# A change to a kernel

A Trainium2 kernel in raw Bass. Each change is traced through the code before it is run; then its result is given, and at the end why.

## The inputs

From the reference program:

~~~python
D_MODEL = 1024
BATCH = 1
SEQ = 1024
DEPTH = 1
PLE_DIM = 256
RWKV_WIDTH = 512
RWKV_HEAD = 64
RWKV_HEADS = RWKV_WIDTH // RWKV_HEAD
DECAY_LORA = 64
AAA_LORA = 64
GATE_LORA = 128
GMLP_WIDTH = D_MODEL - RWKV_WIDTH
GMLP_HEADS = 8
GMLP_HEAD = GMLP_WIDTH // GMLP_HEADS
CHUNK = 128
D_FF = 2816
RMS_EPS = 1e-6
LN_EPS = 1e-5
GN_EPS = 64e-5
RWKV_COLS = 3 * RWKV_WIDTH + DECAY_LORA + AAA_LORA + GATE_LORA
IN_COLS = RWKV_COLS + 2 * GMLP_WIDTH
RWKV_SPLITS = (RWKV_WIDTH, 2 * RWKV_WIDTH, 3 * RWKV_WIDTH,
               3 * RWKV_WIDTH + DECAY_LORA, 3 * RWKV_WIDTH + DECAY_LORA + AAA_LORA)
kernel_name = 'hybrid_rwkv7_chunked_gmlp_macaron_ple'
~~~

The reference program's inputs, by name, type and shape:

~~~text
x: float32 [1, 1024, 1024]
p: float32 [1, 1, 1024, 256]
norm_ffn1: float32 [1, 1024]
ffn1_w1: float32 [1, 1024, 2816]
ffn1_w3: float32 [1, 1024, 2816]
ffn1_w2: float32 [1, 2816, 1024]
norm_mix: float32 [1, 1024]
w_in: float32 [1, 1024, 2816]
shift_mu: float32 [1, 1792]
rwkv_w0: float32 [1, 512]
rwkv_w_decay: float32 [1, 64, 512]
rwkv_a0: float32 [1, 512]
rwkv_w_aaa: float32 [1, 64, 512]
rwkv_w_gate: float32 [1, 128, 512]
rwkv_k_k: float32 [1, 512]
rwkv_k_a: float32 [1, 512]
rwkv_r_k: float32 [1, 8, 64]
rwkv_gn_g: float32 [1, 512]
rwkv_gn_b: float32 [1, 512]
sgu_ln_g: float32 [1, 512]
sgu_ln_b: float32 [1, 512]
sgu_w_s: float32 [1, 8, 128, 128]
sgu_b_s: float32 [1, 8, 128]
w_out: float32 [1, 1024, 1024]
norm_ffn2: float32 [1, 1024]
ffn2_w1: float32 [1, 1024, 2816]
ffn2_w3: float32 [1, 1024, 2816]
ffn2_w2: float32 [1, 2816, 1024]
norm_ple: float32 [1, 1024]
w_ple_gate: float32 [1, 1024, 1024]
w_ple: float32 [1, 256, 1024]
norm_final: float32 [1024]
~~~

## The kernel

This version passes the check below. Parts that the changes do not touch are left out, as marked.

~~~python
from contextlib import ExitStack
import numpy as np
import concourse.bass as bass
from concourse import mybir
F32 = mybir.dt.float32
F32R = mybir.dt.float32r
U32 = mybir.dt.uint32
ALU = mybir.AluOpType
ACT = mybir.ActivationFunctionType
AX_X = mybir.AxisListType.X
P = 128
NB = 512
# ... lines 13 to 18 left out
    def __init__(self, name, iters, body, first_unit, ring, start, raw_ring, unit=UNIT):
        self.name, self.iters, self.body, self.first = name, iters, body, first_unit
# ... lines 21 to 30 left out
def build(nc, io, out):
    x, p = io["x"], io["p"]
    T, D = x.shape[1], x.shape[2]
    F = io["ffn1_w1"].shape[2]
    KD = D // P
    HALVES = T // NB
    TT = T // P
# ... lines 38 to 40 left out
    IN_COLS = io["w_in"].shape[2]
    assert D == UNIT and HALVES == 2 and FT % 2 == 0 and IN_COLS % (2 * P) == 0
    stages, unit = {}, 0
    for name, iters, body, ring, start, raw_ring, width in (
        ("ffn1", FT // 2, 6, SPLIT_SLOTS, 0, RAW_SLOTS, UNIT),
        ("w_in", IN_COLS // P // 2, 2, 2, 0, 2, UNIT),
        ("w_out", KD // 2, 2, 2, 0, 2, UNIT),
        ("ffn2", FT // 2, 6, SPLIT_SLOTS, 2, RAW_SLOTS, UNIT),
        ("gate", KD // 2, 2, 2, 2, 2, UNIT + KP * P),
# ... lines 50 to 52 left out
    G = RWKV_HEADS = io["rwkv_r_k"].shape[1]
    HD = io["rwkv_r_k"].shape[2]
    RW = RWKV_HEADS * HD
    KR = RW // P
    C = P
    CHUNKS = T // C
    SHIFTED = io["shift_mu"].shape[1] // P
    ZT = IN_COLS // P
# ... lines 61 to 63 left out
    with ExitStack() as ctx:
# ... lines 65 to 70 left out
        hT = sb("hT", [P, KD, T])
        aH_at = here()
        aH = sb("aH", [P, KD, T], F32R)
# ... lines 74 to 84 left out
        VECTORS = {}
        n_rows = 0
# ... lines 87 to 91 left out
        vecs = sb("vecs", [P, n_rows])
        inv_width = sb("inv_width", [P, 1])
        zero = sb("zero", [P, 1])
        neg_half = sb("neg_half", [P, 1])
        rms_eps = sb("rms_eps", [P, 1])
        psum = ctx.enter_context(nc.psum_tensor("psum", [P, 8, NB], F32))
        sq_at = here()
        sq = sb("sq", [P, 4, NB])
# ... lines 100 to 119 left out
        spaces = [[hid_at, nc.sbuf_usable_end],
                  [wH_at + 2 * UNIT * 4, wH_at + 6 * UNIT * 4],
                  [wL_at + 2 * UNIT * 4, wL_at + 6 * UNIT * 4],
                  [sq_at, sq_at + 8 * NB * 4],
                  [aH_at, aH_at + KD * T * 4],
                  [raw_at, raw_at + UNIT * 4]]
        used = [(a + 31) // 32 * 32 for a, _ in spaces]
        placed = {}
        def over(name, shape, dt=F32, space=None):
            size = int(np.prod(shape[1:])) * (1 if dt == mybir.dt.uint8 else 4)
            size = (size + 31) // 32 * 32
            for n in (range(len(spaces)) if space is None else space):
                if used[n] + size <= spaces[n][1]:
                    at = used[n]
                    used[n] += size
                    placed[name] = at
                    return nc.alloc_sbuf_tensor_at(name, shape, dt, offset=at)
            raise AssertionError(f"no room for {name}: {[(b - u) for (a, b), u in zip(spaces, used)]}")
        def within(name, shape, other, offset):
# ... lines 139 to 146 stand in the diff
            w_gate = over("w_gate", [P, RW], F32, CONST)
            w0_rows = over("w0_rows", [P, RW], F32, CONST)
# ... lines 149 to 153 left out
            b_s = over("b_s", [P, KR, P], F32, CONST)
# ... lines 155 to 167 stand in the diff
            e_neg = over("e_neg", [P, KR, C], F32, WORK)
# ... lines 169 to 179 left out
            gv = over("gv", [P, RW], F32, WORK)
# ... lines 181 to 187 stand in the diff
            xq = over("xq", [P, G, 2, C], F32, WORK)
            mq = over("mq", [P, G, 2, C], F32, WORK)
            xT = over("xT", [P, G, C], F32, WORK)
            yb = over("yb", [P, G, C], F32, WORK)
# ... lines 192 to 202 stand in the diff
            vn = over("vn", [P, NB], F32, WORK)
            mixed = over("mixed", [P, KR, C], F32, WORK)
            decay_sums = shape_masks[:, 0:2 * C]
# ... lines 206 to 214 left out
        w_free = sem("w_free")
        const_ready = sem("const_ready")
        made = sem("made")
        x_ready = [sem(f"x_ready{i}") for i in range(TT // 2)]
        x_turned = sem("x_turned")
        vecs_turned = sem("vecs_turned")
        vecs_ready = sem("vecs_ready")
        x_used_act = sem("x_used_act")
        x_used_dve = sem("x_used_dve")
        tiles = HALVES * KD
        SUMMED_BY_POOL = ("ffn1", "mix", "ple")
        NORM_PER = dict(squared=tiles, summed=tiles, spread=HALVES, rooted=HALVES, inverted=HALVES,
                        high=tiles, ready=tiles)
        norm = {k: sem(f"norm_{k}") for k in NORM_PER}
# ... lines 229 to 232 left out
        def in_norm(name, k, count):
            order = SUMMED_BY_POOL if k in ("squared", "summed") else NORMS
            return order.index(name) * NORM_PER[k] + count
# ... lines 236 to 242 left out
        fin = {k: sem(f"result_{k}") for k in ("turned", "copied", "stored0", "stored1", "stored2", "stored3")}
# ... lines 244 to 250 stand in the diff
            mix_consts = sem("mix_consts")
            mix_made = sem("mix_made")
            ws_turned = sem("ws_turned")
            ws_placed = sem("ws_placed")
# ... lines 255 to 258 left out
            w_out_added = sem("w_out_added")
            zout_free = sem("zout_free")
            z_scratch = nc.dram_tensor("z_scratch", (ZT * P, T + 1), F32, kind="Internal").ap()
# ... lines 262 to 273 left out
            def at(name, c, k=None):
                n = PER[name]
                return (c + 2) * n + (n if k is None else k)
# ... lines 277 to 286 left out
        def _(sp):
            def tile_source(s, i, j):
                if s.name in io_w:
# ... lines 290 to 293 left out
# ... lines 294 to 310 stand in the diff
                with sp.Fori(0, s.iters) as i:
# ... lines 312 to 330 left out
        def _(pool):
# ... lines 332 to 351 left out
                            pool.tensor_copy(sums[:, h, :], sq[:, n % 4, :]).then_inc(norm["summed"], 1)
# ... lines 353 to 378 left out
            def wide(name, k=KR):
                v = VECTORS[name]
                return vecs[:, v:v + k].unsqueeze(2).to_broadcast([P, k, C])
            def pool_lora(c):
# ... lines 383 to 402 stand in the diff
                pool.wait_ge(ev["a_ready"], at("a_ready", c))
# ... lines 404 to 409 left out
# ... lines 410 to 415 stand in the diff
# ... lines 416 to 420 left out
            def pool_tail(c, par):
                pool.wait_ge(ev["var"], at("var", c))
                pool.tensor_tensor(var[:], var[:], neg_half[:].to_broadcast([P, G]), ALU.pow).then_inc(ev["y_rs"], 1)
                pool.wait_ge(ev["y_rs"], at("y_rs", c))
                pool.tensor_tensor(heads(yc[:]), heads(yc[:]), head_wide(var[:]), ALU.mult).then_inc(ev["y_fin"], 1)
                for k, (op, other) in enumerate(((ALU.mult, gn_g), (ALU.add, gn_b), (ALU.add, bv),
                                                 (ALU.mult, g_nat[par]))):
                    pool.wait_ge(ev["y_fin"], at("y_fin", c, k + 1))
                    pool.tensor_tensor(yc[:], yc[:], other[:], op).then_inc(ev["y_fin"], 1)
            def pool_rest(c, par, first, last):
# ... lines 431 to 443 left out
                pool.tensor_tensor(heads(bv[:]), heads(v_nat[:]), head_wide(bonus[:, par, :]),
                                   ALU.mult).then_inc(ev["bv"], 1)
                if not last:
# ... lines 447 to 465 stand in the diff
# ... lines 466 to 477 left out
                for j in range(ahead):
# ... lines 479 to 484 stand in the diff
# ... lines 485 to 491 left out
        def _(pe):
# ... lines 493 to 497 left out
# ... lines 498 to 504 stand in the diff
                for t in range(h * (TT // 2), (h + 1) * (TT // 2)):
                    if t % 2 == 0:
                        pe.wait_ge(x_ready[t // 2], 16)
                    for q in range(2):
                        if t >= 2:
                            pe.wait_ge(x_used_dve if q == 0 else x_used_act, t - 1)
                        for k in range(4):
                            m = pe.transpose(psum[:, 4 + 2 * (t % 2) + q, k * P:(k + 1) * P],
                                             xs[:, t, (4 * q + k) * P:(4 * q + k + 1) * P], ident[:])
# ... lines 514 to 520 stand in the diff
                    s = ffn["ffn1" if name == "mix" else "ffn2"]
                    pe.wait_ge(s["added"], 4 + FT // 2 * 2 * KD)
                if name == "ffn2":
                    pe.wait_ge(tile_summed, in_tiles(name, tiles))
                else:
                    pe.wait_ge(norm["summed"], in_norm(name, "summed", (h + 1) * KD))
                pe.matmul(psum[:, 4 + h, :], inv_width[:].to_broadcast([P, P]), sums[:, h, :],
                          start=True, stop=True).then_inc(norm["spread"], 1)
            def ready(name, h, k):
                pe.wait_ge(norm["ready"], in_norm(name, "ready", h * KD + k + 1))
            def ffn_products(name, st):
# ... lines 532 to 534 left out
                def group(i, first):
                    for f in range(2):
                        for h in range(HALVES):
                            for w in range(2):
# ... lines 539 to 544 left out
                                for k in range(KD):
                                    if first and f == 0 and w == 0:
                                        ready(name, h, k)
                                    m = products(psum[:, bank, :], st.split_at(u) + k * P,
                                                 aH[:, k, half(h)], aL[:, k, half(h)],
# ... lines 550 to 557 stand in the diff
# ... lines 558 to 604 left out
                pe.wait_ge(tile_summed, in_tiles("final", tiles - (2 if h == 0 else 0)))
# ... lines 606 to 622 left out
            def w_in_products(st):
                pe.sem_inc(win["copied"], 4)
                def group(i, first):
                    for j in range(2):
                        pe.wait_ge(w_split, i * 2 + (st.first + j + 1 + RAW_SLOTS))
                        for h in range(HALVES):
                            n = 2 * j + h
                            pe.wait_ge(win["copied"], i * 4 + (n + 1))
                            for k in range(KD):
                                if first and j == 0:
                                    ready("mix", h, k)
                                m = products(psum[:, n, :], st.split_at(j) + k * P, aH[:, k, half(h)],
                                             aL[:, k, half(h)], k == 0, k == KD - 1)
                            m.then_inc(win["done"], 1)
                            if first and j == 0:
                                spread_sums("mix", h)
                group(0, True)
                with pe.Fori(1, st.iters) as i:
                    group(i, False)
# ... lines 642 to 648 stand in the diff
                            if first and j == 0:
                                pe.wait_ge(y_split, h * KD + k + 1)
# ... lines 651 to 656 stand in the diff
                turn_p()
                group(st.iters - 1, False, True)
            def turn_spatial():
                pe.wait_ge(mix_consts, 16 * MIX_CONSTS)
                for h in range(8):
                    m = pe.transpose(psum[:, 4 + h // 4, (h % 4) * P:(h % 4 + 1) * P], ws_rows[:, h, :], ident[:])
                    if h % 4 == 3:
                        m.then_inc(ws_turned, 1)
# ... lines 665 to 670 left out
            def mm(out, lhsT, rhs, start=True, stop=True):
# ... lines 672 to 679 stand in the diff
# ... lines 680 to 684 left out
# ... lines 685 to 721 stand in the diff
                        m = mm(psum[:, 6, 2 * k:2 * k + 2], rkT[:, k, :], rk_heads[:, k, :])
                    m.then_inc(ev["bonus_raw"], 1)
            def pe_turn_y(c):
                pe.wait_ge(ev["y_fin"], at("y_fin", c))
                for k in range(KR):
                    m = pe.transpose(psum[:, 4, k * P:(k + 1) * P], yc[:, k * P:(k + 1) * P], ident[:])
                m.then_inc(ev["y_turned"], 1)
# ... lines 729 to 835 left out
            def pe_outputs_start(pr):
# ... lines 837 to 843 left out
                for h in range(G):
# ... lines 845 to 861 stand in the diff
            pe_mix()
            w_out_products(stages["w_out"])
            ffn_products("ffn2", stages["ffn2"])
# ... lines 865 to 867 left out
        def _(act):
# ... lines 869 to 900 stand in the diff
            def hidden(name, st):
                s = ffn[name]
                def group(i, first):
                    for f in range(2):
                        for h in range(HALVES):
                            n = 2 * f + h
                            if first and f == 0:
                                root(name, h)
                            act.wait_ge(s["scaled"], i * 4 + (n + 1))
                            act.activation(silu[:, h, :], silu[:, h, :], ACT.Silu).then_inc(s["silued"], 1)
                            act.wait_ge(s["product"], i * 4 + (n + 1))
                            act.activation(hidH[:, f, half(h)], hid[:, h, :], ACT.Copy).then_inc(s["high"], 1)
# ... lines 913 to 928 left out
                def group(i, first):
                    for m in range(4):
                        if first and m < 2:
                            root("ple", m)
                        act.wait_ge(gate["scaled"], i * 4 + (m + 1))
                        act.activation(silu[:, m % 2, :], silu[:, m % 2, :],
                                       ACT.Sigmoid).then_inc(gate["sigmoid"], 1)
# ... lines 936 to 954 left out
            def store_z(st):
# ... lines 956 to 958 left out
                with act.Fori(0, st.iters) as i:
                    for j in range(2):
                        act.wait_ge(z_stored[j], i * 16 + 16)
                        act.sem_inc(zout_free, 1)
                        act.wait_ge(win["copied"], i * 4 + (4 + 2 * j + 2))
# ... lines 964 to 974 stand in the diff
# ... lines 975 to 1007 left out
            def act_place_y(c):
                act.wait_ge(ev["y_turned"], at("y_turned", c))
                act.activation(y_out[:, 0:KR, bass.ds(c * C, C)],
                               psum[:, 4, :].rearrange("p (k c) -> p k c", c=P),
                               ACT.Copy).then_inc(ev["y_placed"], 1)
# ... lines 1013 to 1017 left out
            def act_copy_nat(c):
                for n, (bank, dst) in enumerate(((2, b_nat), (3, k_nat), (0, v_nat))):
# ... lines 1020 to 1022 left out
                    if n == 2:
                        act.wait_ge(ev["y_raw"], at("y_raw", c - 1))
                        act.wait_ge(ev["bv"], at("bv", c - 1))
                    act.activation(dst[:], psum[:, bank, :], ACT.Copy).then_inc(ev["nat_copied"], 1)
            def act_rest(c, par, first, last):
# ... lines 1028 to 1033 stand in the diff
                act.wait_ge(ev["gmk"], at("gmk", c))
                act.activation(by_parity(gv[:]), parities(6), ACT.Copy).then_inc(ev["gmk_copied"], 1)
# ... lines 1036 to 1053 left out
                act.wait_ge(ev["yc"], at("yc", c))
                act.activation(ysq[:], yc[:], ACT.Square).then_inc(ev["ysq"], 1)
            def act_mix():
# ... lines 1057 to 1075 stand in the diff
            g = VECTORS["norm_ffn1"]
            for h in range(HALVES):
# ... lines 1078 to 1085 stand in the diff
            load_mix_consts()
# ... lines 1087 to 1091 left out
            split_p()
# ... lines 1093 to 1099 stand in the diff
                highs("ple", VECTORS["norm_ple"], h, after_adds("ffn2", st_ffn2))
# ... lines 1101 to 1109 left out
        def _(dve):
            def half(h):
                return slice(h * NB, (h + 1) * NB)
# ... lines 1113 to 1178 left out
            def scale_z(st):
                def group(i, first):
                    for j in range(2):
                        dve.wait_ge(zout_free, i * 2 + (j + 1))
                        for h in range(HALVES):
                            n = 2 * j + h
                            dve.wait_ge(win["done"], i * 4 + (n + 1))
                            if h == 1:
                                dve.sem_inc(w_free, 1)
                            if first and j == 0:
                                invert("mix", h)
                            dve.tensor_tensor(zout[:, j, 1 + h * NB:1 + (h + 1) * NB], psum[:, n, :],
                                              rs[:, h, :], ALU.mult).then_inc(win["copied"], 1)
                group(0, True)
                with dve.Fori(1, st.iters) as i:
                    group(i, False)
            def split_p():
                for t in range(TT):
                    dve.wait_ge(pT["high"], t + 1)
                    dve.tensor_tensor(pTL[:, :, t * P:(t + 1) * P],
                                      psum[:, 6 + t % 2, 0:PLE].rearrange("p (k c) -> p k c", c=P),
                                      pTH[:, :, t * P:(t + 1) * P].bitcast(F32), ALU.subtract).then_inc(pT["ready"], 1)
            def gate_adds(st):
                def group(i, first, last):
# ... lines 1203 to 1238 left out
            def place_spatial():
                for g in range(2):
                    dve.wait_ge(ws_turned, g + 1)
                    dve.tensor_tensor(wsT[:, 4 * g:4 * g + 4, :],
# ... lines 1243 to 1256 stand in the diff
                    dve.wait_ge(ev["v_stats"], at("v_stats", c))
# ... lines 1258 to 1270 stand in the diff
                    dve.wait_ge(ev["exps"], at("exps", c, 3))
                    dve.tensor_tensor(prT[par][:, :, 1, :], rz, e_in[:], ALU.mult).then_inc(ev["pr_ready"], 1)
# ... lines 1273 to 1291 stand in the diff
# ... lines 1292 to 1342 left out
                dve.tensor_scalar(mean[:], mean[:], 1.0 / HD, None, ALU.mult).then_inc(ev["mean"], 1)
# ... lines 1344 to 1354 left out
            def dve_variance(c):
                dve.wait_ge(ev["ysq"], at("ysq", c))
                dve.tensor_reduce(var[:], ysq[:].rearrange("p (h d) -> p h d", d=HD), AX_X, ALU.add
                                  ).then_inc(ev["var"], 1)
                dve.wait_ge(ev["var"], at("var", c, 1))
# ... lines 1360 to 1390 stand in the diff
                split_p()
# ... lines 1392 to 1402 stand in the diff
            hidden_and_adds("ffn1", stages["ffn1"], "mix")
            scale_z(stages["w_in"])
            place_spatial()
            dve_mix()
            add_w_out(stages["w_out"])
            hidden_and_adds("ffn2", stages["ffn2"], "ple")
# ... lines 1409 to 1414 left out
def shape_constants(P=128, levels=6):
# ... lines 1416 to 1427 left out
def kernel(**inputs):
# ... lines 1429 to 1433 left out
    for name in _INS:
        a = np.ascontiguousarray(inputs[name])
        arrays[f"in_{name}"] = a
        io[name] = nc.dram_tensor(f"in_{name}", a.shape, mybir.dt.from_np(a.dtype), kind="ExternalInput").ap()
    arrays["in_masks"] = shape_constants()
    io["masks"] = nc.dram_tensor("in_masks", arrays["in_masks"].shape, F32, kind="ExternalInput").ap()
# ... lines 1440 to 1442 left out
~~~

## The check

Each version is built for the chip and then run in the instruction-level simulator with its race detector on. The run must end, and the outputs must be finite and agree with the reference within bounds. A version can fail by a data race, a semaphore race, a deadlock, NaN or inf, wrong values, a read of memory that it has not written, or a refusal by the build. The simulator fills memory that was never written with NaN and refuses most reads of bytes that still belong to an earlier tile.

## Change 1, to the kernel above

~~~diff
--- before.py
+++ after.py
@@ -139,8 +139,8 @@
             return nc.alloc_sbuf_tensor_at(name, shape, F32, offset=placed[other] + offset)
         if True:
             CONST = (1, 2, 0)
-            WORK = (4, 3, 2, 1, 5, 0)
-            LATE = (3, 2, 1, 5, 0)
+            WORK = (4, 3, 2, 1, 5, 6, 0)
+            LATE = (3, 2, 1, 5, 6, 0)
             zout = over("zout", [P, 2, T + 1], F32, (0,))
             shape_masks = over("shape_masks", [P, io["masks"].shape[1]], F32, CONST)
             w_lora = over("w_lora", [P, RW], F32, CONST)
@@ -155,13 +155,17 @@
             rk_heads = over("rk_heads", [P, KR, 2], F32, CONST)
             ka_rest = over("ka_rest", [P, KR], F32, CONST)
             ws_rows = over("ws_rows", [P, 8, P], F32, (0,))
+            zs = over("zs", [P, SHIFTED, C], F32, (0,))
+            spaces.append([used[0], spaces[0][1]])
+            used.append(used[0])
+            spaces[0][1] = placed["zs"]
             used[0] = placed["zout"]
             y_out = nc.alloc_sbuf_tensor_at("y_out", [P, KD, T], F32, offset=aL_at)
-            zc = over("zc", [P, SHIFTED, C + 1], F32, WORK)
+            EARLY = (2, 1, 5)
+            zc = over("zc", [P, SHIFTED, C + 1], F32, (3,))
             gc = over("gc", [P, 2 * KR, C], F32, WORK)
-            zs = over("zs", [P, SHIFTED, C], F32, WORK)
-            tanh_w = over("tanh_w", [P, C], F32, WORK)
-            sig_g = over("sig_g", [P, C], F32, WORK)
+            tanh_w = over("tanh_w", [P, C], F32, EARLY)
+            sig_g = over("sig_g", [P, C], F32, EARLY)
             sig_w = over("sig_w", [P, RW], F32, WORK)
             e_in = over("e_in", [P, KR, C], F32, WORK)
             e_ex = over("e_ex", [P, KR, C], F32, WORK)
@@ -181,7 +185,7 @@
             b_nat = over("b_nat", [P, RW], F32, WORK)
             k_nat = over("k_nat", [P, RW], F32, WORK)
             v_nat = over("v_nat", [P, RW], F32, WORK)
-            g_nat = [over(f"g_nat{b}", [P, RW], F32, WORK) for b in range(2)]
+            g_nat = [over(f"g_nat{b}", [P, RW], F32, LATE) for b in range(2)]
             bonus = over("bonus", [P, 2, G], F32, WORK)
             kk_rn = over("kk_rn", [P, G], F32, WORK)
             nT = over("nT", [P, G, C], F32, WORK)
@@ -192,11 +196,11 @@
             u_nat = within("u_nat", [P, RW], "yb", RW * 4)
             state = over("state", [P, KR, HD], F32, WORK)
             state_sum = over("state_sum", [P, KR, HD], F32, WORK)
-            yc = over("yc", [P, RW], F32, WORK)
-            ysq = over("ysq", [P, RW], F32, WORK)
-            bv = over("bv", [P, RW], F32, WORK)
-            mean = over("mean", [P, G], F32, WORK)
-            var = over("var", [P, G], F32, WORK)
+            yc = over("yc", [P, RW], F32, LATE)
+            ysq = over("ysq", [P, RW], F32, LATE)
+            bv = over("bv", [P, RW], F32, LATE)
+            mean = over("mean", [P, G], F32, LATE)
+            var = over("var", [P, G], F32, LATE)
             v_stats = over("v_stats", [P, 6], F32, WORK)
             v_mv = over("v_mv", [P, 2], F32, WORK)
             v_rs = over("v_rs", [P, 1], F32, WORK)
@@ -244,7 +248,7 @@
         def items(last):
             return [(0, 0), (1, 0), (0, 1), (1, 1)] if last else [(0, 0), (0, 1), (1, 0), (1, 1)]
         def frees(m, last):
-            return (2 if m == 3 else 0) if last else m % 2
+            return (1 if m >= 2 else 0) if last else m % 2
         if True:
             win = {k: sem(f"w_in_{k}") for k in ("done", "copied")}
             z_stored = [sem("z_stored0"), sem("z_stored1")]
@@ -294,17 +298,22 @@
                     return rows_of(w2, m)
                 return columns_of({"w_in": "w_in", "w_out": "w_out", "gate": "w_ple_gate"}[s.name],
                                   i * 2 + j, KD)
+            def load_u_and_v(c):
+                sp.dma_start(gc[:], z_scratch[SHIFTED * P:ZT * P, bass.ds(c * C + 1, C)]
+                             .rearrange("(k p) c -> p k c", p=P)).then_inc(ev["g_loaded"], 16)
             def load_chunk(c):
                 sp.wait_ge(ev["shifted"], at("shifted", c - 1))
                 sp.dma_start(zc[:], z_scratch[0:SHIFTED * P, bass.ds(c * C, C + 1)]
                              .rearrange("(k p) c -> p k c", p=P)).then_inc(ev["z_loaded"], 16)
+                if isinstance(c, int):
+                    for j in range(2):
+                        sp.wait_ge(z_stored[j], 16 * (1 + ZT // 2))
                 sp.wait_ge(ev["sgu"], at("sgu", c - 1))
-                sp.dma_start(gc[:], z_scratch[SHIFTED * P:ZT * P, bass.ds(c * C + 1, C)]
-                             .rearrange("(k p) c -> p k c", p=P)).then_inc(ev["g_loaded"], 16)
+                load_u_and_v(c)
             for s in stages.values():
                 if s.name == "w_out":
                     for j in range(2):
-                        sp.wait_ge(z_stored[j], 16 * (1 + ZT // 2))
+                        sp.wait_ge(z_stored[j], 16 * (1 + SHIFTED // 2))
                     load_chunk(0)
                     with sp.Fori(1, CHUNKS) as c:
                         load_chunk(c)
@@ -383,20 +392,27 @@
                 pool.wait_ge(ev["z_loaded"], at("z_loaded", c))
                 pool.wait_ge(ev["a_raw"], at("a_raw", c - 1))
                 shift(c, slice(LORA, SHIFTED), 0)
-            def pool_front(c):
+            def pool_v_rs(c):
+                pool.wait_ge(ev["v_ve"], at("v_ve", c))
+                pool.tensor_tensor(v_rs[:], v_mv[:, 1:2], neg_half[:], ALU.pow).then_inc(ev["v_rs"], 1)
+            def pool_front(c, first=False):
                 pool.wait_ge(ev["nat_turned"], at("nat_turned", c - 1))
                 pool.wait_ge(ev["pr_ready"], at("pr_ready", c - 1))
                 pool.wait_ge(ev["k_ready"], at("k_ready", c - 1))
                 shift(c, slice(0, LORA), 3)
                 pool.wait_ge(ev["shifted"], at("shifted", c))
+                if first:
+                    pool.wait_ge(win["copied"], 4 + 2 * ZT)
+                    for j in range(2):
+                        pool.wait_ge(z_stored[j], 16 * (1 + ZT // 2))
                 pool.wait_ge(ev["kk_unit"], at("kk_unit", c - 1))
                 pool.wait_ge(ev["b_ready"], at("b_ready", c - 1))
                 kz, rz = zs[:, KR:2 * KR, :], zs[:, 0:KR, :]
                 pool.tensor_tensor(kkT[:], kz, wide("rwkv_k_k"), ALU.mult).then_inc(ev["kk_raw"], 1)
                 pool.wait_ge(ev["kk_raw"], at("kk_raw", c, 1))
                 pool.tensor_tensor(tmpT[:], kkT[:], kkT[:], ALU.mult).then_inc(ev["kk_raw"], 1)
-                pool.wait_ge(ev["v_ve"], at("v_ve", c))
-                pool.tensor_tensor(v_rs[:], v_mv[:, 1:2], neg_half[:], ALU.pow).then_inc(ev["v_rs"], 1)
+                if not first:
+                    pool_v_rs(c)
                 pool.wait_ge(ev["kk_clamped"], at("kk_clamped", c))
                 pool.tensor_tensor(kk_rn[:], kk_rn[:], neg_half[:].to_broadcast([P, G]),
                                    ALU.pow).then_inc(ev["kk_rn"], 1)
@@ -410,6 +426,8 @@
                 pool.wait_ge(ev["kp"], at("kp", c))
                 pool.wait_ge(ev["bonus_raw"], at("bonus_raw", c - 1))
                 pool.tensor_tensor(rkT[:], rz, kpT[:], ALU.mult).then_inc(ev["rk"], 1)
+                if first:
+                    pool_v_rs(c)
                 pool.wait_ge(ev["v_norm"], at("v_norm", c))
                 pool.tensor_tensor(vn[:], vn[:], ln_g[:], ALU.mult).then_inc(ev["v_affine"], 1)
                 pool.wait_ge(ev["v_affine"], at("v_affine", c, 1))
@@ -447,19 +465,15 @@
                     pool_front(c + 1)
             for s in stages.values():
                 if s.name == "w_out":
-                    pool.wait_ge(win["copied"], 4 + 2 * ZT)
-                    for j in range(2):
-                        pool.wait_ge(z_stored[j], 16 * (1 + ZT // 2))
+                    pool_lora(0)
+                    pool_front(0, True)
                     pool.wait_ge(ws_placed, 2)
                     pool.memset(state[:], 0.0).then_inc(mix_made, 1)
-                    pool_lora(0)
-                    pool_front(0)
                     pool_rest(0, 0, True, False)
                     with pool.Fori(0, CHUNKS // 2 - 1) as i:
                         for b in range(2):
                             pool_rest(i * 2 + (1 + b), 1 - b, False, False)
                     pool_rest(CHUNKS - 1, 1, False, True)
-                    pool_tail(CHUNKS - 1, 1)
                 per = 2 if s.name == "gate" else 1
                 def split_tile(i, j, freed):
                     u = i * s.body + (s.first + j)
@@ -479,6 +493,8 @@
                     u = s.first + j
                     split_tile(0, j, {"w_in": u + 1, "gate": s.first + 3}.get(
                         s.name, u + 1 + SPLIT_SLOTS - s.ring))
+                if s.name == "w_out":
+                    pool_tail(CHUNKS - 1, 1)
                 if s.name in NORM_OF:
                     norm_part(NORM_OF[s.name])
                 for j in range(ahead, s.body):
@@ -498,7 +514,6 @@
             def half(h):
                 return slice(h * NB, (h + 1) * NB)
             def turn_vecs():
-                pe.wait_ge(made, 7)
                 pe.wait_ge(const_ready, 16 * len(VECTORS))
                 pe.transpose(psum[:, 0, 0:n_rows], vec_rows[:], ident[0:n_rows, 0:n_rows]).then_inc(vecs_turned, 1)
             def turn_x(h):
@@ -514,7 +529,6 @@
                         m.then_inc(x_turned, 1)
             def spread_sums(name, h):
                 if name == "ffn1" and h == 0:
-                    turn_x(1)
                     pe.wait_ge(x_used_dve, TT)
                     pe.wait_ge(x_used_act, TT)
                 if name in ("mix", "ple"):
@@ -550,8 +564,13 @@
                                                  k == 0, k == KD - 1)
                                 if w == 1:
                                     m.then_inc(s["up"], 1)
-                            if first and f == 0:
+                                elif first and name == "ffn1" and f == 0 and h == 0:
+                                    turn_x(1)
+                            if first and f == 0 and name != "ffn1":
                                 spread_sums(name, h)
+                            if first and f == 0 and name == "ffn1" and h == 1:
+                                for half_ in range(HALVES):
+                                    spread_sums(name, half_)
                     for f in range(2):
                         pe.wait_ge(w_split, i * 6 + (st.first + 4 + f + 1 + RAW_SLOTS))
                     for h in range(HALVES):
@@ -642,7 +661,7 @@
             def w_out_products(st):
                 pe.sem_inc(w_out_added, 4)
                 def group(i, first, last):
-                    for n, (j, h) in enumerate(items(last)):
+                    for n, (j, h) in enumerate(items(first or last)):
                         pe.wait_ge(w_split, i * 2 + (st.first + j + 1 + RAW_SLOTS))
                         pe.wait_ge(w_out_added, i * 4 + (n + 1))
                         for k in range(KD):
@@ -651,6 +670,8 @@
                             m = products(psum[:, n, :], st.split_at(j) + k * P, aH[:, k, half(h)],
                                          aL[:, k, half(h)], k == 0, k == KD - 1)
                         m.then_inc(w_out_done, 1)
+                        if first and n == 1:
+                            pe_turn_y(CHUNKS - 1)
                 group(0, True, False)
                 with pe.Fori(1, st.iters - 1) as i:
                     group(i, False, False)
@@ -672,8 +693,8 @@
                 return pe.matmul(out, lhsT, rhs, start=start, stop=stop)
             def bank3(b):
                 return psum[:, b, :].rearrange("p (k c) -> p k c", c=P)
-            def pe_front(piece, c, par):
-                if piece == 0:
+            def pe_front(piece, c, par, rwkv=True, sgu=True):
+                if piece == 0 and rwkv:
                     pe.wait_ge(ev["lora_in"], at("lora_in", c, 1))
                     pe.wait_ge(ev["gram_used"], at("gram_used", c - 1, 9))
                     mm(psum[:, 4, :], tanh_w[0:64, :], w_lora[0:64, :]).then_inc(ev["w_raw"], 1)
@@ -685,37 +706,38 @@
                     pe.wait_ge(ev["lora_in"], at("lora_in", c))
                     pe.wait_ge(ev["gmk_copied"], at("gmk_copied", c - 1))
                     mm(psum[:, 6, :], sig_g[:], w_gate[:]).then_inc(ev["g_raw"], 1)
-                if piece == 1:
+                if piece == 1 and rwkv:
+                    pe.wait_ge(ev["w_sig"], at("w_sig", c))
+                    pe.wait_ge(ev["a_ready"], at("a_ready", c))
+                    for k in range(KR):
+                        m = mm(psum[:, 4 + k // 2, (k % 2) * 2 * C:(k % 2 + 1) * 2 * C],
+                               sig_w[:, k * P:(k + 1) * P], decay_sums)
+                    m.then_inc(ev["decays"], 1)
+                if piece == 1 and sgu:
                     pe.wait_ge(ev["gelu"], at("gelu", c))
                     pe.wait_ge(ev["sgu"], at("sgu", c - 1))
                     pe.wait_ge(ev["gmk_copied"], at("gmk_copied", c - 1))
                     for k in range(KR):
                         m = pe.transpose(psum[:, 7, k * P:(k + 1) * P], gc[:, KR + k, :], ident[:])
                     m.then_inc(ev["v_turned"], 1)
-                    pe.wait_ge(ev["w_sig"], at("w_sig", c))
-                    pe.wait_ge(ev["a_ready"], at("a_ready", c))
-                    for k in range(KR):
-                        m = mm(psum[:, 4 + k // 2, (k % 2) * 2 * C:(k % 2 + 1) * 2 * C],
-                               sig_w[:, k * P:(k + 1) * P], decay_sums)
-                    m.then_inc(ev["decays"], 1)
-                if piece == 2:
+                if piece == 2 and rwkv:
                     pe.wait_ge(ev["kk_raw"], at("kk_raw", c))
                     pe.wait_ge(ev["g_ready"], at("g_ready", c))
                     for k in range(KR):
                         m = mm(psum[:, 6, 2 * k:2 * k + 2], tmpT[:, k, :], head_cols)
                     m.then_inc(ev["kk_sums"], 1)
-                if piece == 3:
+                if piece == 3 and rwkv:
                     pe.wait_ge(ev["kk_rn"], at("kk_rn", c))
                     for h in range(G):
                         m = mm(psum[rows(h), 6, (h // 2) * P:(h // 2 + 1) * P],
                                kk_rn[:, h:h + 1].to_broadcast([P, HD]), ident[:])
                     m.then_inc(ev["kk_spread"], 1)
-                if piece == 4:
+                if piece == 4 and sgu:
                     pe.wait_ge(ev["v_affine"], at("v_affine", c))
                     for h in range(8):
                         m = mm(psum[rows(h), 7, (h // 2) * P:(h // 2 + 1) * P], vn[:, cols(h)], wsT[:, h, :])
                     m.then_inc(ev["mixed"], 1)
-                if piece == 5:
+                if piece == 5 and rwkv:
                     pe.wait_ge(ev["rk"], at("rk", c))
                     pe.wait_ge(ev["kk_unit"], at("kk_unit", c))
                     for k in range(KR):
@@ -845,17 +867,20 @@
                     mm(psum[rows(h), 7, (h // 2) * HD:(h // 2 + 1) * HD], k_nat[:, cols(h)], v_nat[:, cols(h)],
                        h < 2, False)
             def pe_mix():
+                pe.wait_ge(mix_made, 3)
+                for piece in range(6):
+                    pe_front(piece, 0, 0, sgu=False)
+                for piece in range(6):
+                    pe_front(piece, 0, 0, rwkv=False)
                 pe.wait_ge(mix_made, 4)
-                for piece in range(6):
-                    pe_front(piece, 0, 0)
                 pe_rest(0, 0, True, False)
                 with pe.Fori(0, CHUNKS // 2 - 1) as i:
                     for b in range(2):
                         pe_rest(i * 2 + (1 + b), 1 - b, False, False)
                 pe_rest(CHUNKS - 1, 1, False, True)
-                pe_turn_y(CHUNKS - 1)
+            pe.wait_ge(made, 7)
+            turn_x(0)
             turn_vecs()
-            turn_x(0)
             ffn_products("ffn1", stages["ffn1"])
             w_in_products(stages["w_in"])
             turn_spatial()
@@ -869,32 +894,40 @@
             def half(h):
                 return slice(h * NB, (h + 1) * NB)
             def load_x():
-                for c in range(TT // 2):
+                def load_rows(c):
                     act.dma_start(xs[:, 2 * c:2 * c + 2, :],
                                   x[0, 2 * c * P:(2 * c + 2) * P, :].rearrange("(t q) c -> q t c", q=P)
                                   ).then_inc(x_ready[c], 16)
+                load_rows(0)
+                load_rows(1)
                 for name, row in VECTORS.items():
                     v = io[name]
                     v = (v.rearrange("(k p) -> k p", p=P) if len(v.shape) == 1 else
                          v.rearrange("o (k p) -> (o k) p", p=P) if len(v.shape) == 2 else
                          v.rearrange("o (k a) c -> (o k) (a c)", a=2))
                     act.dma_start(vec_rows[row:row + v.shape[0], :], v).then_inc(const_ready, 16)
+                load_rows(2)
+                load_rows(3)
             def place_x(h):
                 for t in range(h * (TT // 2), (h + 1) * (TT // 2)):
                     act.wait_ge(x_turned, 2 * t + 2)
                     act.activation(hT[:, 4:8, t * P:(t + 1) * P],
                                    psum[:, 4 + 2 * (t % 2) + 1, :].rearrange("p (k c) -> p k c", c=P),
                                    ACT.Copy).then_inc(x_used_act, 1)
-            def highs(name, gain, h, final, square=True):
+            def high(name, gain, h, k):
+                act.activation(aH[:, k, half(h)], hT[:, k, half(h)], ACT.Copy,
+                               scale=vecs[:, gain + k:gain + k + 1]).then_inc(norm["high"], 1)
+            def square(name, h, k):
+                n = h * KD + k
+                if n >= 4:
+                    act.wait_ge(norm["summed"], in_norm(name, "summed", n - 3))
+                act.activation(sq[:, n % 4, :], hT[:, k, half(h)], ACT.Square).then_inc(norm["squared"], 1)
+            def highs(name, gain, h, final, squares=True):
                 for k in range(KD):
                     final(h, k)
-                    n = h * KD + k
-                    act.activation(aH[:, k, half(h)], hT[:, k, half(h)], ACT.Copy,
-                                   scale=vecs[:, gain + k:gain + k + 1]).then_inc(norm["high"], 1)
-                    if square:
-                        if n >= 4:
-                            act.wait_ge(norm["summed"], in_norm(name, "summed", n - 3))
-                        act.activation(sq[:, n % 4, :], hT[:, k, half(h)], ACT.Square).then_inc(norm["squared"], 1)
+                    high(name, gain, h, k)
+                    if squares:
+                        square(name, h, k)
             def root(name, h):
                 act.wait_ge(norm["spread"], in_norm(name, "spread", h + 1))
                 act.activation(rs[:, h, :], psum[:, 4 + h, :], ACT.Sqrt, bias=rms_eps[:]).then_inc(norm["rooted"], 1)
@@ -964,11 +997,12 @@
                         act.dma_start(z_scratch[bass.ds(i * 2 * P + j * P, P), :],
                                       zout[:, j, :]).then_inc(z_stored[j], 16)
             def act_inputs(c):
-                act.wait_ge(ev["g_loaded"], at("g_loaded", c))
-                act.activation(gc[:], gc[:], ACT.Gelu).then_inc(ev["gelu"], 1)
                 act.wait_ge(ev["shifted"], at("shifted", c, 3))
                 act.activation(tanh_w[0:64, :], zs[0:64, LORA, :], ACT.Tanh).then_inc(ev["lora_in"], 1)
                 act.activation(sig_g[:], zs[:, GATE, :], ACT.Sigmoid).then_inc(ev["lora_in"], 1)
+            def act_gelu(c):
+                act.wait_ge(ev["g_loaded"], at("g_loaded", c))
+                act.activation(gc[:], gc[:], ACT.Gelu).then_inc(ev["gelu"], 1)
             def act_front(piece, c, par):
                 if piece == 0:
                     act.wait_ge(ev["a_raw"], at("a_raw", c))
@@ -1028,6 +1062,7 @@
                 if first:
                     act_copy_nat(c)
                 if not last:
+                    act_gelu(c + 1)
                     act_inputs(c + 1)
                 for g in range(2):
                     act_copy_xt(c, g)
@@ -1057,19 +1092,21 @@
                 act_inputs(0)
                 for piece in range(6):
                     act_front(piece, 0, 0)
+                    if piece == 1:
+                        act_gelu(0)
                 act_rest(0, 0, True, False)
                 with act.Fori(0, CHUNKS // 2 - 1) as i:
                     for b in range(2):
                         act_rest(i * 2 + (1 + b), 1 - b, False, False)
                 act_rest(CHUNKS - 1, 1, False, True)
-                act_place_y(CHUNKS - 1)
+                act.wait_ge(ev["y_placed"], at("y_placed", CHUNKS - 2))
+                act.wait_ge(ev["sgu"], at("sgu", CHUNKS - 1))
+                act.wait_ge(ev["y_raw"], at("y_raw", CHUNKS - 1))
                 for h in range(HALVES):
+                    if h == 1:
+                        act_place_y(CHUNKS - 1)
+                        act.wait_ge(ev["y_placed"], at("y_placed", CHUNKS - 1))
                     for k in range(KD):
-                        if h == 0 and k == 0:
-                            act.wait_ge(ev["y_placed"], at("y_placed", CHUNKS - 1))
-                            act.wait_ge(ev["sgu"], at("sgu", CHUNKS - 1))
-                            act.wait_ge(ev["y_turned"], at("y_turned", CHUNKS - 1))
-                            act.wait_ge(ev["y_fin"], at("y_fin", CHUNKS - 1))
                         act.activation(aH[:, k, half(h)], y_out[:, k, half(h)], ACT.Copy).then_inc(y_high, 1)
             load_x()
             act.wait_ge(made, 7)
@@ -1078,8 +1115,13 @@
                 place_x(h)
                 if h == 0:
                     act.wait_ge(vecs_ready, 1)
-                highs("ffn1", g, h, lambda h, k: k == 0 and (
-                    act.wait_ge(x_used_dve, (h + 1) * (TT // 2)), act.wait_ge(x_used_act, (h + 1) * (TT // 2))))
+                act.wait_ge(x_used_dve, (h + 1) * (TT // 2))
+                act.wait_ge(x_used_act, (h + 1) * (TT // 2))
+                for k in range(KD):
+                    high("ffn1", g, h, k)
+            for h in range(HALVES):
+                for k in range(KD):
+                    square("ffn1", h, k)
             hidden("ffn1", stages["ffn1"])
             for h in range(HALVES):
                 highs("mix", VECTORS["norm_mix"], h, after_adds("ffn1", stages["ffn1"]))
@@ -1093,7 +1135,7 @@
             n = 4 * (stages["w_out"].iters - 1) + 4
             for h in range(HALVES):
                 highs("ffn2", VECTORS["norm_ffn2"], h,
-                      lambda h, k: k == 0 and act.wait_ge(w_out_added, n + 2 * h + 2), square=False)
+                      lambda h, k: k == 0 and act.wait_ge(w_out_added, n + 2 * h + 2), squares=False)
             hidden("ffn2", stages["ffn2"])
             st_ffn2 = stages["ffn2"]
             for h in range(HALVES):
@@ -1243,14 +1285,14 @@
                                       psum[:, 4 + g, :].rearrange("p (h c) -> p h c", c=P),
                                       strict_incl[:, C:2 * C].unsqueeze(1).to_broadcast([P, 4, C]),
                                       ALU.mult).then_inc(ws_placed, 1)
-            def dve_front(piece, c, par):
+            def dve_front(piece, c, par, rwkv=True, sgu=True):
                 kz, rz = zs[:, KR:2 * KR, :], zs[:, 0:KR, :]
                 bank7 = psum[:, 7, :].rearrange("p (k c) -> p k c", c=P)
-                if piece == 0:
+                if piece == 0 and rwkv:
                     dve.wait_ge(ev["w_raw"], at("w_raw", c))
                     dve.wait_ge(ev["decays"], at("decays", c - 1))
                     dve.tensor_tensor(sig_w[:], psum[:, 4, :], w0_rows[:], ALU.add).then_inc(ev["w_biased"], 1)
-                if piece == 1:
+                if piece == 1 and sgu:
                     dve.wait_ge(ev["v_turned"], at("v_turned", c))
                     dve.bn_stats(v_stats[:], psum[:, 7, :]).then_inc(ev["v_stats"], 1)
                     dve.wait_ge(mix_consts, 16 * MIX_CONSTS)
@@ -1258,13 +1300,14 @@
                     dve.bn_aggr(v_mv[:], v_stats[:]).then_inc(ev["v_mv"], 1)
                     dve.wait_ge(ev["v_mv"], at("v_mv", c))
                     dve.tensor_scalar(v_mv[:, 1:2], v_mv[:, 1:2], 1e-5, None, ALU.add).then_inc(ev["v_ve"], 1)
-                if piece == 2:
+                if piece == 2 and rwkv:
                     dve.wait_ge(ev["kk_sums"], at("kk_sums", c))
                     dve.tensor_scalar(kk_rn[:], psum[:, 6, 0:G], 1e-24, None, ALU.max).then_inc(ev["kk_clamped"], 1)
+                if piece == 2 and sgu:
                     dve.wait_ge(ev["v_rs"], at("v_rs", c))
                     dve.tensor_scalar(vn[:], psum[:, 7, :], v_mv[:, 0:1], v_rs[:], ALU.subtract,
                                       ALU.mult).then_inc(ev["v_norm"], 1)
-                if piece == 3:
+                if piece == 3 and rwkv:
                     dve.wait_ge(ev["kk_spread"], at("kk_spread", c))
                     dve.tensor_tensor(kkT[:], kkT[:], psum[:, 6, :].rearrange("p (k c) -> p k c", c=P),
                                       ALU.mult).then_inc(ev["kk_unit"], 1)
@@ -1273,19 +1316,20 @@
                     dve.wait_ge(ev["kk_unit"], at("kk_unit", c))
                     dve.tensor_tensor(prT[par][:, :, 0, :], kkT[:], e_ex[:], ALU.mult).then_inc(ev["pr_ready"], 1)
                     dve.tensor_tensor(tmpT[:], kkT[:], aT[:], ALU.mult).then_inc(ev["kk_a"], 1)
-                if piece == 4:
+                if piece == 4 and rwkv:
                     dve.wait_ge(ev["kk_a"], at("kk_a", c))
                     dve.wait_ge(ev["gram"], at("gram", c - 1))
                     dve.scalar_tensor_tensor(out=bT[:], in0=tmpT[:], scalar=-1.0, in1=e_neg[:],
                                              op0=ALU.mult, op1=ALU.mult).then_inc(ev["b_ready"], 1)
                     dve.wait_ge(ev["kp"], at("kp", c))
                     dve.tensor_tensor(kT[:], kpT[:], e_neg[:], ALU.mult).then_inc(ev["k_ready"], 1)
+                if piece == 4 and sgu:
                     dve.wait_ge(ev["mixed"], at("mixed", c))
                     dve.tensor_tensor(mixed[:], bank7, b_s[:], ALU.add).then_inc(ev["mixed_b"], 1)
                     dve.wait_ge(ev["mixed_b"], at("mixed_b", c))
                     dve.tensor_tensor(y_out[:, KR:2 * KR, bass.ds(c * C, C)], mixed[:], gc[:, 0:KR, :],
                                       ALU.mult).then_inc(ev["sgu"], 1)
-                if piece == 5:
+                if piece == 5 and rwkv:
                     dve.wait_ge(ev["bonus_raw"], at("bonus_raw", c))
                     dve.tensor_copy(bonus[:, par, :], psum[:, 6, 0:G]).then_inc(ev["bonus"], 1)
             def dve_rest(c, par, first, last):
@@ -1360,31 +1404,36 @@
                 dve.tensor_scalar(var[:], var[:], 1.0 / HD, 64e-5, ALU.mult, ALU.add).then_inc(ev["var"], 1)
             def dve_mix():
                 for piece in range(6):
-                    dve_front(piece, 0, 0)
+                    dve_front(piece, 0, 0, sgu=False)
+                for piece in range(6):
+                    dve_front(piece, 0, 0, rwkv=False)
                 dve.wait_ge(mix_made, 4)
                 dve_rest(0, 0, True, False)
                 with dve.Fori(0, CHUNKS // 2 - 1) as i:
                     for b in range(2):
                         dve_rest(i * 2 + (1 + b), 1 - b, False, False)
                 dve_rest(CHUNKS - 1, 1, False, True)
-                for h in range(HALVES):
+            def add_w_out(st):
+                def y_low(h):
                     for k in range(KD):
                         dve.wait_ge(y_high, h * KD + k + 1)
                         dve.tensor_tensor(aL[:, k, half(h)], y_out[:, k, half(h)],
                                           aH[:, k, half(h)].bitcast(F32), ALU.subtract).then_inc(y_split, 1)
-            def add_w_out(st):
                 def group(i, first, last):
-                    for n, (j, h) in enumerate(items(last)):
+                    for n, (j, h) in enumerate(items(first or last)):
                         dve.wait_ge(w_out_done, i * 4 + (n + 1))
-                        if frees(n, last):
-                            dve.sem_inc(w_free, frees(n, last))
+                        if frees(n, first or last):
+                            dve.sem_inc(w_free, frees(n, first or last))
                         hk = hT[:, bass.ds(i * 2 + j, 1), half(h)].rearrange("p a c -> p (a c)")
                         dve.tensor_tensor(hk, hk, psum[:, n, :], ALU.add).then_inc(w_out_added, 1)
                         dve.wait_ge(w_out_added, i * 4 + (n + 5))
                         sum_square("ffn2", i * 4 + (n + 1), hk, n, h, first and j == 0)
+                        if first and n == 0:
+                            y_low(1)
                         if last and n == 1:
                             for k in range(KD):
                                 low("ffn2", 0, k)
+                y_low(0)
                 group(0, True, False)
                 with dve.Fori(1, st.iters - 1) as i:
                     group(i, False, False)
@@ -1392,11 +1441,12 @@
                 group(st.iters - 1, False, True)
                 for k in range(KD):
                     low("ffn2", 1, k)
-            dve.wait_ge(vecs_turned, 1)
-            dve.tensor_copy(vecs[:], psum[:, 0, 0:n_rows]).then_inc(vecs_ready, 1)
-            dve.wait_ge(vecs_ready, 1)
             for h in range(HALVES):
                 place_x(h)
+                if h == 0:
+                    dve.wait_ge(vecs_turned, 1)
+                    dve.tensor_copy(vecs[:], psum[:, 0, 0:n_rows]).then_inc(vecs_ready, 1)
+                    dve.wait_ge(vecs_ready, 1)
                 dve.wait_ge(x_used_act, (h + 1) * (TT // 2))
                 for k in range(KD):
                     low("ffn1", h, k)
~~~

### Trace

1. The hunks in order.
   - Spaces: WORK and LATE gain index 6. `zs` goes to the top of space 0, after `ws_rows`. Space 6 is the tail behind `zs`. `zc` goes to space 3 (sq), `tanh_w` and `sig_g` to EARLY (2,1,5), and g_nat, yc, ysq, bv, mean, var to LATE.
   - `frees`: last gives 1 for m>=2.
   - sp: `load_chunk(0)` starts after the shifted tiles of z; the u/v load waits for all of z.
   - pool: lora/front(0) move ahead of the `ws_placed` wait and memset, `pool_v_rs` moves, and `pool_tail` goes after the first split tiles.
   - pe: turn_x order, `spread_sums` for ffn1, w_out item order, `pe_turn_y` inside w_out, pe_front split into rwkv and sgu.
   - act: x loads, squares, gelu, place_y between the halves.
   - dve: split front, y_low in `add_w_out`, vecs copied after place_x(0).

2. Sizes. `zs`: SHIFTED = (1536+256)/128 = 14, so 14*128*4 = 7168 bytes. `zc`: 14*129*4 = 7224 bytes. Space 3 is 8*512*4 = 16384 bytes; LATE tiles begin there, so 9160 bytes remain after zc. `zout` is 2*1025*4 = 8200 bytes. Full totals depend on lines left out (hid_at, KR tiles), so the sum cannot be formed. Space 6's `used` starts at used[0], a multiple of 32 if sizes are rounded; the end is `spaces[0][1]`. Space 0's end becomes placed["zs"], and its used returns to zout, so WORK tiles may overlay zout and ws_rows, as before.

3. Is zs live while zout is? pool_lora(0) writes zs while act stores z. zs lies above ws_rows, disjoint from zout. Constants in space 0 before zs may be overlaid by WORK tiles only if `used[0]=placed["zout"]` runs past zout into CONST tiles. The passing code had that same rewind; CONST is (1,2,0), so constants may land in space 0 only when 1 and 2 are full. ws_rows is dead once turned; pool then waits for ws_placed before memset. Does anything written before that wait lie over ws_rows or zout? pool_front waits `win["copied"]` and both z_stored full counts after its zs shifts, before kkT. That covers zout for pool's later writes, and downstream.

4. Which writes precede that? tanh_w, sig_g (act) in EARLY 2,1,5: the wL, wH and raw spaces. Space 1 is wH_at+2*UNIT*4 to 6 units, space 2 likewise wL. The w_in ring is 2 slots with start 0, so tiles 0 and 1 lie outside these. Space 5 is raw_at + UNIT*4, raw slot 0; w_in's raw ring is 2. So tanh_w in space 2 or 1 is safe if there is room. Space 2's free size is unseen, but fits need 512 bytes each. zc in sq: last use of sq in the mix norm is squares summed by pool in the w_in stage. Pool summed them itself before it issued the increment that led to `shifted`... sp waits z_stored, which depends on zout copied with rs inverted, which depends on all sums spread. Closed.

5. Other writes before the gate: `sig_w` is in WORK: dve writes `sig_w` after `w_raw`, which needs pe after w_in_products and turn_spatial, and mix_made 3. WORK first is space 4 (aH, 32 KiB): gc 8*512=4096, sig_w 2048, e_in 2048, e_ex 2048, and so on, so sig_w is at 4096 within aH. aH is read by w_in matmuls. pe issues w_raw after its w_in matmuls; a matmul on PE completes in program order, by the Trainium skill's tensor engine page. tanh_w product's completion thus implies w_in reads are done. dve's scale_z precedes on dve. Closed. Act: act_front(0) piece 0 waits a_raw, also PE. aT and e_in may sit anywhere in WORK; e_* come in aH order early. `gc` is in aH: sp loads it after z_stored full, which follow the last w_in matmul copy. Closed.

6. Is z_stored threshold 16*(1+SHIFTED//2)=16*8 right? Each z_stored[j] starts at 16 (the wait is i*16+16) and each store adds 16; tile i*2+j. After 7 stores per j, tiles 0..13 are stored: 14 tiles. ZT = (1792+1024)/128 = 22, 11 stores. Stores on one j: the act wait `z_stored[j], i*16+16` precedes the next store's zout_free, so one in flight per j. Value 128 means exactly 7 landed? zout of iteration i is refilled only after store i-1, and store i needs copied. Store 8 cannot be issued before store 7 completes. Closed. sp waiting in the middle of an ongoing count: wait_ge 128 met by unique increments. DRAM ranges: zc reads rows 0..1791; later stores write rows from 1792. Disjoint.

7. sp order: before `w_out` stage, weight loads for w_in already issued; load_chunk(0) waits z_stored full, sgu start. Inside Fori, `isinstance(c,int)` is false. Fine. sgu for load 1 needs dve_front(0), which depends on pool. pool_lora(0): has pool by then done w_in splits? Yes, in program order.

8. Deadlock over pe sgu split: pe does rwkv pieces 0..5, then sgu. dve likewise. Pool first: kk_raw, then kk_clamped (dve rwkv piece 2), kk_rn, ..., rk, then v_rs after v_ve (dve sgu 1), then v_norm, v_affine. act: pieces 0,1, then gelu(0), then 2..5. pe rwkv piece 1 needs w_sig, a_ready; piece 2 needs g_ready; none needs gelu. act's gelu waits on g_loaded, sp, which needs z_stored full; act issued those stores already. pe piece 5 needs rk. dve piece 3 needs act exps. If act piece 2+ waits for exps' decays, fine. act piece 4/5 with sgu? lines left out. dve piece 5 rwkv `bonus`. bank 6 and 7 use: sgu bank 7 only; bonus bank 6. Does the pe `sgu` front transposing into bank 7 clash with earlier users? place_spatial banks 4,5; rwkv piece 0 writes bank 4 with pe, needing wsT copied: previously `mix_made 4` and pool memset after ws_placed gave that. Now pe waits only mix_made 3, then writes bank 4 (`w_raw`) while dve may still be reading banks 4 and 5 in place_spatial.

9. What orders that? pe waits lora_in, gram_used (c-1=-1: start value by sem_inc). lora_in comes from act after `shifted` from pool. Pool's front no longer follows `ws_placed`. pe's turn_spatial increments ws_turned, then pe_mix: `pe.wait_ge(mix_made, 3)`. What makes mix_made's 3 is in left-out lines. pool's memset is the only shown one. mix_made reaching 4 previously required three others plus memset; if 3 others are on dve after place_spatial, the wait closes it; if on pool or act, not. The number 3 also raises a semaphore question: can memset stand in for one of the three? Pool's memset follows pool_front(0), which needs kk_clamped from dve, which needs pe past the wait. So memset always comes after. That count is sound.

10. Does place_spatial finish first otherwise? sig_w on dve is in order after place_spatial, but the bank 4 write precedes it. place_spatial waits ws_turned; multiplies with `strict_incl`, which is derived from shape_masks after mix_consts. The three mix_made producers are left out: lines 1057–1075 contexts among them. The pe wait on left-out lines 665–670, directly after turn_spatial's ws_turned, could include a ws_placed wait. Those lines decide; the printed ones neither show nor exclude it.

11. w_out. First group now items(True): (0,0),(1,0),(0,1),(1,1), banks n. frees(m, last) gives m>=2: 1 each, at the done of (0,1) and (1,1); tile j=0 is finished after n=2, j=1 after n=3. Correct; total 2. In group, `i*2+(st.first+j+1+RAW_SLOTS)` for j=1 at n=1: needs both tiles split; the split of the first `ahead` precedes pool_tail, as placed. pe: `if first and j==0` wait y_split h*KD+k+1: n=0 waits 1..8, then n=1 (j=1, h=0) already met, then pe_turn_y, n=2 waits 9..16. y_split is raised by dve y_low(0), then group, n=0, y_low(1). dve y_low(1) waits y_high 9.., act after place_y, after y_turned, after pe n=1. pe n=1 needs w_out_added n+1=2: initial sem_inc 4. No cycle. pool: sums for ffn2 use tile_summed, on dve.

12. Tail: y_fin from pool after split tiles. Bank 4 pe_turn_y versus other users: spread_sums("ffn2") later. Act place_y reads bank 4. Half 0 of y_out covers chunks 0-3; y_placed at CHUNKS-2 covers them. aH writes at half 0 while yc, ysq, bv, g_nat, mean and var are live: these moved to LATE, out of space 4. gn_g, gn_b are CONST. pool_tail's neg_half is outside. aH half 0 overlays gc, sig_w: act waits sgu, y_raw. y_raw of last chunk implies PE is done; pool_tail's yc, bv, g_nat and var are LATE. `state` update in last chunk: state_sum in WORK may write after; likely skipped for last. Weight slots: the split tiles write wH, wL slots 0,1 and read raw; space 5 is raw slot 0. LATE includes 5, and w_out's raw ring is 2: sp loads w_out raw tiles only after its free. LATE tiles falling in space 5 need 3,2,1 full. Space 3 has 9160 left for six tiles of about 2 KiB: 2*2048+3*2048=10240, so one goes to 2 or 1. sq is rewritten by dve sum_square for ffn2 only after w_out_done n=0.

13. Does sum_square("ffn2") at n=0 write sq while pool_tail still reads yc/g_nat in sq? Dve sum_square at n=0 runs before y_low(1), with pe's n=0 done not dependent on y_fin. The helper's buffers are in left-out lines; ffn2 is not in SUMMED_BY_POOL, and act skips squares, so dve forms them somewhere, with `n, h` passed. If its scratch is sq[:, n], bank n=0 is sq bytes 0–2047, i.e. zc, dead by then; n=1 is 2048–4095, also zc; n=2 follows y_low(1), after the tail. zc occupying 7224 bytes at the front covers n=0..3 up to 7224. That placement would close it for sq[:, n].

14. ffn1: pe turn_x(1) after first group's w==0, h==0 matmuls in bank unseen; turn_x uses banks 4–7. Scaled-up h=0 banks 0..3 presumably. act high for h=1 needs turn_x(1); pe's h=0 needs ready h=0, from act/dve half 0. dve place_x(0) then vecs: turn_vecs after turn_x(0), bank 0. act waits vecs_ready. dve low h=0 then place_x(1). pe's group product h=0 before turn_x(1): first w only. No cycle. spread_sums uses bank 4+h; turn_x uses are waited. Squares start after all highs; summed by pool, in n order.

15. Forecast: the riskiest access is the bank 4 write of w_raw against place_spatial, whose guard depends on unprinted lines. `mix_made, 3` was chosen so that three others count; most plausibly these include dve or act work. The remaining orders close, so a pass is somewhat favoured, with a race on banks 4 and 5 the first alternative.

Verdict before the run: it passes the check (chance of passing: 62 in 100).

### Result

The version failed with a data race.

~~~text
PsumBankConflict: PSUM bank conflict (core 0): PE WRITE(psum) and the earlier DVE READ(psum) both use PSUM bank 4, partitions 0-31, and nothing orders them: the earlier instruction is DVE instruction #442 and engine PE is only synchronized with DVE instructions through #441.
Prior Instruction I-6935 : DVE TensorTensor wait:S[ws_turned]>=1 out=[dt.float32@wsT_62_set:[[1024, 128], [1, 512]]] in=[dt.float32@psum_set+2048:[[4096, 128], [1, 512]], dt.float32@shape_masks_54_set+768:[[1666, 128], [0, 4], [1, 128]]] op=AluOpType.mult  update:S[ws_placed]++1
Current Instruction I-2312 :  PE Matmult wait:S[c_gram_used]>=19 out=[dt.float32@psum_set+2048:[[4096, 128], [1, 512]]] in=[dt.float32@w_lora_55_set:[[512, 64], [1, 512]], dt.float32@tanh_w_71_set:[[128, 64], [1, 128]]] start_tensor_calc=True stop_tensor_calc=True tile_size=(64, 128) tile_position=(0, 0)  update:S[c_w_raw]++1
~~~

## Trying a fix

Steps 8 and 9 found it: `w_raw`'s write of bank 4 waits on `c_gram_used`, while DVE #442, `place_spatial`'s first product, is unordered; PE knows DVE through #441. `mix_made, 3` does not cover it. PE needs `ws_placed` at 2, covering bank 5 too; pool may stay early.

~~~diff
--- before.py
+++ after.py
@@ -869,4 +869,5 @@
             def pe_mix():
                 pe.wait_ge(mix_made, 3)
+                pe.wait_ge(ws_placed, 2)
                 for piece in range(6):
                     pe_front(piece, 0, 0, sgu=False)
~~~

Both DVE products raise `ws_placed`, so a count of 2 puts their reads of banks 4 and 5 before every front matmul. PE has issued `turn_spatial` already and DVE needs nothing from `pe_mix`, so no cycle appears. The main risk is a second fault behind this one: the early half of `aH`, the moved tail, or an overlay whose placement rests on left-out lines. Chance of passing: 76 in 100.

The patched version passed the check.

The pass confirms that `ws_placed` at 2 orders the pair the run reported; the patched version was not run on a chip. It cures the fault and gives up only the front's overlap with `place_spatial`; bank 4 alone needs a count of 1. "DVE needs nothing from `pe_mix`" holds for `place_spatial`, not for `dve_mix`, which waits on `w_raw`. No run tested the change's other hunks alone.

## Why change 1 failed

Before the change the pool waited for `ws_placed` before it shifted chunk 0 and before the memset that feeds `mix_made`, so both `lora_in` and `mix_made` at 4 carried the order to the PE. The change took away both paths.

The Trainium skill's PSUM page gives the rule: two engines on one bank and quadrant at once collide. On a chip an overlap can raise `PSUM_COLLISION`, and the colliding reads mostly return wrong data.

The trace in hindsight. Step 15 went wrong, and step 10 left the deciding question open. Steps 8 and 9 found the exact pair, but step 15 let it pass because "most plausibly these include dve or act work", an assumption about who raises `mix_made`. The printed code gives it no support, and DVE or ACT work would help only if it came after `place_spatial`. The only printed carrier of `ws_placed` was the pool's wait, followed by `pool.memset(state[:], 0.0).then_inc(mix_made, 1)`, and a count of 3 lets the PE start before that memset. Step 10 then kept open a possible extra wait, though the passing kernel had the pool's path and needed none. It also counts lines 1057 to 1075 among the left-out places of the `mix_made` producers, but the diff prints those lines, and none of them raises `mix_made`.

Step 15 named banks 4 and 5. The run reported bank 4 only. The printed bank 5 write, `decays`, waits for `w_sig`, which follows `sig_w` on the DVE, behind `place_spatial` in program order. The matmul that raises `a_raw` stands on left-out lines, so whether bank 5 was exposed through it stays open.

Step 12 speaks of "six tiles" for 10240 bytes: that sum has five tiles of 2048, and `mean` and `var` add to it. Steps 2 and 12 also leave out the rounding to 32 bytes in `over`: `zc` takes 7232 bytes, so at most 9152 remain, not 9160. Both steps also treat that rest as free for the LATE tiles, but `WORK` tries space 3 right after space 4, and WORK tiles placed before `g_nat` may already stand there.

To carry over. When a change moves an engine's work ahead of a wait, or lowers a wait count to skip one increment, list which other engines reached their order through it, and check what they access next, in PSUM by bank and quadrant and in SBUF by bytes, against the conflicting accesses that were ordered only by that path.
